# A change to a kernel

A Trainium2 kernel in Tile. Each change is traced through the code before it is run; then its result is given, and at the end why.

## The inputs

From the reference program:

~~~python
D_MODEL = 1024
BATCH = 1
SEQ = 1024
DEPTH = 1
D_HY = D_MODEL
HY_ORDER = 2
HY_SHORT_CONV = 3
HY_EMB_DIM = 33
HY_FILTER_HIDDEN = 64
HY_FAST_DECAY_PCT = 0.3
HY_SLOW_DECAY_PCT = 1.5
HY_DECAY_TARGET = 1e-2
HY_FILTER_OUT_STD = 0.01
HY_COLS = (HY_ORDER + 1) * D_HY
SSD_EXPAND = 2
D_SSM = SSD_EXPAND * D_MODEL
SSD_HEADDIM = 64
SSD_HEADS = D_SSM // SSD_HEADDIM
SSD_GROUPS = 8
SSD_STATE = 128
SSD_CONV = 5
SSD_CHUNK = 128
SSD_CONV_DIM = D_SSM + 2 * SSD_GROUPS * SSD_STATE
SSD_DT_MIN = 1e-3
SSD_DT_MAX = 1e-1
SSD_COLS = D_SSM + SSD_CONV_DIM + 2 * SSD_HEADS
N_BRANCH = 2
GATE_COLS = N_BRANCH * D_MODEL
IN_COLS = HY_COLS + SSD_COLS + GATE_COLS
N_EXPERTS = 64
TOP_K = 8
N_EXPERT_GROUPS = 8
TOPK_GROUPS = 4
D_EXPERT = 256
D_SHARED = 256
ROUTED_SCALE = 2.5
MOE_BLOCK = 128
DN_ALPHA = (2.0 * DEPTH) ** 0.25
DN_BETA = (8.0 * DEPTH) ** -0.25
LN_EPS = 1e-5
RMS_EPS = 1e-5
kernel_name = "hyena_ssd_gated_moe_deepnorm_block"
~~~

The reference program's inputs, by name, type and shape:

~~~text
x: float32 [1, 1024, 1024]
w_in: float32 [1, 1024, 11328]
b_in: float32 [1, 11328]
hy_conv_w: float32 [1, 3, 3072]
hy_conv_b: float32 [1, 3072]
hy_f_w1: float32 [1, 33, 64]
hy_f_b1: float32 [1, 64]
hy_f_freq1: float32 [1, 64]
hy_f_w2: float32 [1, 64, 64]
hy_f_b2: float32 [1, 64]
hy_f_freq2: float32 [1, 64]
hy_f_w3: float32 [1, 64, 64]
hy_f_b3: float32 [1, 64]
hy_f_freq3: float32 [1, 64]
hy_f_w4: float32 [1, 64, 4096]
hy_bias: float32 [1, 2, 1024]
ssd_conv_w: float32 [1, 5, 4096]
ssd_conv_b: float32 [1, 4096]
ssd_dt_bias: float32 [1, 2, 32]
ssd_a_log: float32 [1, 2, 32]
ssd_d: float32 [1, 32]
ssd_norm_w: float32 [1, 2048]
w_hy_branch: float32 [1, 1024, 1024]
w_ssd_branch: float32 [1, 2048, 1024]
w_out: float32 [1, 1024, 1024]
b_out: float32 [1, 1024]
ln1_g: float32 [1, 1024]
ln1_b: float32 [1, 1024]
router_w: float32 [1, 1024, 64]
router_bias: float32 [1, 64]
exp_w_gate: float32 [1, 64, 1024, 256]
exp_w_up: float32 [1, 64, 1024, 256]
exp_w_down: float32 [1, 64, 256, 1024]
sh_w_gate: float32 [1, 1024, 256]
sh_w_up: float32 [1, 1024, 256]
sh_w_down: float32 [1, 256, 1024]
ln2_g: float32 [1, 1024]
ln2_b: float32 [1, 1024]
~~~

## The kernel

This version passes the check below. Parts that the changes do not touch are left out, as marked.

~~~python
import math
from contextlib import ExitStack, contextmanager
import numpy as np
import concourse.bass as bass
import concourse.tile as tile
from concourse import mybir
from concourse._compat import with_exitstack
F32 = mybir.dt.float32
F32R = mybir.dt.float32r
BF = mybir.dt.bfloat16
I32 = mybir.dt.int32
I16 = mybir.dt.int16
AF = mybir.ActivationFunctionType
ALU = mybir.AluOpType
PSUM = bass.MemoryType.PSUM
X_AXIS = mybir.AxisListType.X
P = 128
# ... lines 18 to 20 left out
L = 1024
KT = D // P
ALPHA = 2.0 ** 0.25
def bcast(ap, dims):
    return bass.AP(ap.tensor, ap.offset, dims)
def free(v, dims):
    return bass.AP(v.tensor, v.offset, [list(v.ap[0])] + dims)
# ... lines 28 to 30 left out
class Kern:
# ... lines 32 to 53 left out
    def bank(self, tag="A"):
        return self.psp.tile([P, 512], F32, name="bank" + tag, tag="bank" + tag, bufs=self.pscfg[tag])
    def split(self, src, hi, lo, lo_eng=None, scale=1.0):
        nc = self.nc
        nc.scalar.activation(hi, src, AF.Copy, scale=scale)
        (lo_eng or nc.vector).tensor_tensor(lo, src, hi.bitcast(F32), ALU.subtract)
    def mm3(self, out, sh, sl, mh, ml, first, last):
        mm = self.nc.tensor.matmul
        mm(out, sh, mh, start=first, stop=False)
        mm(out, sh, ml, start=False, stop=False)
        mm(out, sl, mh, start=False, stop=last)
# ... lines 65 to 108 left out
    def load_xt(self, pool, lp):
        nc, a = self.nc, self.a
        self.xt = [None, None]
        for h in (1, 0):
            self.xt[h] = [pool.tile([P, 4, L], F32R, name=f"xt{n}{h}") for n in "hl"]
# ... lines 114 to 119 left out
        for i, t in enumerate(rows):
            for h in range(2):
# ... lines 122 to 125 left out
                src = ps.rearrange("p (j t) -> p j t", t=P)
                self.split(src, *[v[:, :, i * P:(i + 1) * P] for v in self.xt[h]])
# ... lines 128 to 132 left out
    def w_split(self, pool, raw, n=P):
        hi = pool.tile([P, KT, P], F32R, name="whi", bufs=2)
        lo = pool.tile([P, KT, P], F32R, name="wlo", bufs=2)
        self.split(raw[:, :, :n], hi[:, :, :n], lo[:, :, :n], self.nc.gpsimd)
        return hi, lo
    def proj_cm(self, w, n, hook):
        hi, lo = w
        ps = [self.bank()[:n, :], self.bank()[:n, :]]
        mm = self.nc.tensor.matmul
        for k in range(KT):
            hook(k)
            xh, xl = [v[:, k % 4] for v in self.xt[k // 4]]
            for wt, x, f, l in ((hi, xh, 1, 0), (hi, xl, 0, 0), (lo, xh, 0, 1)):
                for h in range(2):
                    mm(ps[h], wt[:, k, :n], x[:, h * 512:(h + 1) * 512],
                       start=(k == 0 and f == 1), stop=(k == KT - 1 and l == 1))
# ... lines 149 to 155 stand in the diff
        t = pool.tile([P, n], F32, name=name, bufs=bufs)
        self.nc.sync.dma_start(t, src.to_broadcast([P, n]) if False else bass.AP(src.tensor, src.offset, [[0, P], [1, n]]))
        return t
    def dt_jobs(self, pool, tmp, tmp2):
        nc, a = self.nc, self.a
        TT, STT, TS = nc.vector.tensor_tensor, nc.vector.scalar_tensor_tensor, nc.vector.tensor_scalar
        cols = [a["b_in"][0, 9216:9280], a["ssd_dt_bias"].rearrange("o d h -> (o d h)")]
        bt = [pool.tile([64, 1], F32, name=f"dtb{i}") for i in range(2)]
        for t, v in zip(bt, cols):
            nc.sync.dma_start(t, bass.AP(v.tensor, v.offset, [[1, 64], [1, 1]]))
        al = self.rowb(pool, a["ssd_a_log"].rearrange("o d h -> o (d h)"), 64, "alog")
        self.drow = self.rowb(pool, a["ssd_d"], 32, "drow")
        ones = pool.tile([P, P], F32, name="onesm")
        nc.vector.memset(ones, 1.0)
        TT(bt[0], bt[0], bt[1], ALU.add)
        nc.scalar.activation(al, al, AF.Exp)
        TS(al, al, -1.0, None, ALU.mult)
        ta = tmp.tile([P, 8, 256], F32, name="zs", bufs=1).rearrange("p a b -> p (a b)")
        tb = tmp2.tile([P, 8, 256], F32, name="st", bufs=1).rearrange("p a b -> p (a b)")
        x, e, s, s2 = [ta[:, i * 512:(i + 1) * 512] for i in range(4)]
        q, av = tb[:, 0:512], tb[:, 512:1024]
        at = tb[:64, 1024:2048]
        def c3(v):
            return v.rearrange("p (c h) -> p c h", h=64)
        def evac(ps):
            raw = ta[:64, 0:L]
            for h in range(2):
                nc.scalar.activation(raw[:, h * 512:(h + 1) * 512], ps[h], AF.Identity, bias=bt[0])
        def chain():
            raw = ta[:64, 0:L]
# ... lines 186 to 190 left out
            nc.scalar.activation(e, e, AF.Exp, scale=-1.0)
            TS(s, e, 2.0, None, ALU.add)
# ... lines 193 to 195 left out
            TS(q, s2, 2.0 / 17, 2.0 / 15, ALU.mult, ALU.add)
            for n in (13, 11, 9, 7, 5, 3, 1):
                TT(q, q, s2, ALU.mult)
                TS(q, q, 2.0 / n, None, ALU.add)
            TT(q, q, s, ALU.mult)
            self.dt = pool.tile([P, 8, 64], F32, name="dt")
            STT(self.dt, c3(x), 0.0, c3(q), ALU.max, ALU.add)
            TT(c3(av), self.dt, bass.AP(al.tensor, al.offset, [list(al.ap[0]), [0, 8], [1, 64]]), ALU.mult)
        def sums():
# ... lines 205 to 209 left out
            psE = self.bank("O")
            nc.tensor.matmul(psE, ones, av, start=True, stop=True)
            self.A, self.eA, self.cdec, self.wst = [pool.tile([P, 8, 64], F32, name=n)
                                                    for n in ("Acs", "eA", "cdec", "wst")]
            nc.scalar.copy(self.A, c3(psA))
            nc.scalar.activation(self.eA, c3(psA), AF.Exp)
            nc.scalar.activation(self.cdec, c3(psE), AF.Exp)
            TT(self.wst, c3(psE), self.A, ALU.subtract)
            nc.scalar.activation(self.wst, self.wst, AF.Exp)
            TT(self.wst, self.wst, self.dt, ALU.mult)
        def atr():
            for h in range(2):
                pt = self.bank("SY"[h])
                for j in range(4):
                    nc.tensor.transpose(pt[:64, j * P:(j + 1) * P], self.A[:, h * 4 + j, :], self.ident)
# ... lines 225 to 230 stand in the diff
        TT, STT, TS = nc.vector.tensor_tensor, nc.vector.scalar_tensor_tensor, nc.vector.tensor_scalar
        GT = nc.gpsimd.tensor_tensor
        S = {}
        def hb(t, c, d, n):
            v = t[:, c, d * 32 + 4 * g:d * 32 + 4 * g + 4]
            return bass.AP(v.tensor, v.offset, [list(v.ap[0]), [1, 4], [0, n]])
        def hq(v):
            return v.rearrange("p (h q) -> p h q", q=64)
        def tr(src, dst, h, tag):
            ps = self.bank(tag)
            for j in range(4):
                c = h * 4 + j
                nc.tensor.transpose(ps[:, j * P:(j + 1) * P], src[:, c * P:(c + 1) * P], self.ident)
            nc.scalar.copy(dst[:, h * 4:h * 4 + 4, :], ps.rearrange("p (j t) -> p j t", t=P))
        def t1():
            S["B"] = pool2.tile([P, 8, P], F32, name="Btok", bufs=1)
            for h in range(2):
                tr(tl["B"], S["B"][:, :, :], h, "SO"[h])
        def t1x():
            S["X"] = pool.tile([P, 8, 256], F32, name="Xtok", bufs=1)
            tr(tl["xs0"], S["X"][:, :, 0:P], 1, "S")
        def t2():
            tr(tl["xs1"], S["X"][:, :, P:256], 1, "O")
            tr(tl["xs0"], S["X"][:, :, 0:P], 0, "S")
            tr(tl["xs1"], S["X"][:, :, P:256], 0, "Y")
            S["xw"] = {}
            for c in range(7, 0, -1):
                weigh(c, 1)
        def weigh(c, d):
            xw = pool.tile([P, 256], F32, name="xw", bufs=7)
            GT(hq(xw), hq(S["X"][:, c, :]), hb(self.wst, c, d, 64), ALU.mult)
            S["xw"][d, c] = xw
        def states():
            S["st"] = pool2.tile([P, 8, 256], F32, name="st", bufs=1)
# ... lines 265 to 273 stand in the diff
                ps = self.bank("OSYOSYO"[7 - c])
                nc.tensor.matmul(ps[:, 0:256], S["B"][:, c, :], S["xw"][1, c], start=True, stop=True)
                if c == 7:
                    nc.vector.tensor_copy(st[:, c], ps[:, 0:256])
                else:
                    TT(hq(tf), hq(st[:, c + 1]), hb(self.cdec, c, 1, 64), ALU.mult)
# ... lines 280 to 296 stand in the diff
            S["bcs"] = bcs
        def zs_tr(q):
            if "zs" not in S:
                S["zs"] = pool.tile([P, 8, 256], F32, name="zs", bufs=1)
            for h in range(2):
                tr(tl[f"z{q}"], S["zs"][:, :, q * P:(q + 1) * P], h, "SY"[h])
        def pe1(c):
            tok = slice(c * P, (c + 1) * P)
            cs = self.bank("S")
            nc.tensor.matmul(cs[:, 0:P], tl["B"][:, tok], tl["C"][:, tok], start=True, stop=True)
# ... lines 307 to 314 stand in the diff
            M = S["M"].pop(c)
# ... lines 316 to 380 stand in the diff
            nc.scalar.activation(off[:, 0], yz, AF.Square, accum_out=S["ss"][:, c:c + 1])
        def post1():
            ss = S["ss"]
            TS(ss, ss, 1.0 / 256, 4e-5, ALU.mult, ALU.add)
            S["rs"] = pool.tile([P, 8], F32, name="rs", bufs=2)
            self.rsqrt(S["rs"], ss, pool, 8)
            for c in range(8):
                yz = S["zs"][:, c, :]
                nc.scalar.activation(yz, yz, AF.Copy, scale=S["rs"][:, c:c + 1])
        def post2(q):
            yo = S["zs"][:, :, q * P:(q + 1) * P]
            for h in range(2):
                pt = self.bank("SY"[h])
                for j in range(4):
# ... lines 395 to 401 stand in the diff
            pass
    def rsqrt_steps(self, out, v, pool, n):
        nc = self.nc
        TT, TS = nc.vector.tensor_tensor, nc.vector.tensor_scalar
        t = pool.tile([P, n], F32, name="rsq_t", bufs=2)
        sh = pool.tile([P, n], I32, name="rsq_i", bufs=2)
        TS(sh, v.bitcast(I32), 1, None, ALU.logical_shift_right)
        TS(out.bitcast(I32), sh, -1.0, float(0x5F3759DF), ALU.mult, ALU.add)
        for _ in range(3):
            yield
            TT(t, out, out, ALU.mult)
            TT(t, t, v, ALU.mult)
            yield
            TS(t, t, -0.5, 1.5, ALU.mult, ALU.add)
            TT(out, out, t, ALU.mult)
    def front(self):
        nc, tc, a = self.nc, self.tc, self.a
        self.yss_d = self.scratch("yss", (2048, L))
        self.hy_d = self.scratch("hyc", (3, D, L))
        self.gate_d = self.scratch("gate", (2048, L))
        with ExitStack() as c2:
            c2.enter_context(tc.manual_schedule(engines=MANUAL))
            c2.enter_context(self.psum(A=4, S=1, O=2, Y=1))
            pp = c2.enter_context(tc.tile_pool(name="parp", bufs=1))
            xp = tc.alloc_tile_pool(name="xp", bufs=1, side="right")
            wp = tc.alloc_tile_pool(name="wp", bufs=2, side="right")
# ... lines 428 to 431 left out
            with tc.tile_pool(name="xload", bufs=1) as lp:
# ... lines 433 to 443 left out
                for i, _ in enumerate(xt):
                    if i == 4:
                        ws = {0: self.w_split(wp, raws.pop(0), 64)}
            sp = c2.enter_context(tc.tile_pool(name="sp", bufs=1, reuse_waits="tile"))
            sq = tc.alloc_tile_pool(name="sq", bufs=1)
# ... lines 449 to 451 left out
            units = [("dt", 0)] + [(n, 0) for n in ("xs0", "xs1", "B", "C")]
            start = []
            for g in range(8):
# ... lines 455 to 458 left out
                fill = [(gates if n == "gate" else hy).pop(0) for n in kinds]
                units += [("z0", g), ("z1", g)]
                if g < 7:
                    units += [("xs0", g + 1)] + fill[:2] + [("xs1", g + 1)] + fill[2:] + [("B", g + 1), ("C", g + 1)]
# ... lines 463 to 467 left out
            tl = [dict() for _ in range(8)]
            jobs = [self.ssd_jobs(sp, sq, g, tl[g]) for g in range(8)]
            def chan(kind, i):
# ... lines 471 to 474 left out
                return {"dt": 9216, "B": 7168 + i * P, "C": 8192 + i * P, "hy": i * P, "gate": 9280 + i * P}[kind]
# ... lines 476 to 481 left out
            def split(u):
                if u < len(units):
                    ws[u] = self.w_split(wp, raws.pop(u), width(u))
            def evac(u, ps):
# ... lines 486 to 489 left out
                if kind == "gate":
                    t = wp.tile([P, L], F32, name="accf", bufs=2)
                    for h in range(2):
                        nc.scalar.activation(t[:, h * 512:(h + 1) * 512], ps[h], AF.Tanh, bias=gb[:, i:i + 1], scale=0.5)
                    return t
                brow = chan(kind, i) // P
                if kind in ("z0", "z1"):
                    t, pad = wp.tile([P, L], F32, name="accf", bufs=2), 0
                else:
                    t, pad = wp.tile([P, L + 4], F32, name="pin", bufs=2), (1 if kind == "hy" else 2)
                    nc.gpsimd.memset(t[:, 0:pad], 0.0)
                    nc.gpsimd.memset(t[:, pad + L:pad + L + pad], 0.0)
                for h in range(2):
                    nc.scalar.activation(t[:, pad + h * 512:pad + (h + 1) * 512], ps[h], AF.Identity,
                                         bias=self.pcol(self.c_bin, brow))
                return t
            def post(u, t):
                kind, i = units[u]
                STT = nc.vector.scalar_tensor_tensor
# ... lines 509 to 512 left out
                elif kind == "hy":
                    acc = wp.tile([P, L], F32, name="accf", bufs=2)
                    self.conv(t, acc, 3, [self.pcol(self.c_hcw, k * 24 + i) for k in range(3)], self.pcol(self.c_hcb, i))
                    if i >= 16:
                        v = t[:, 0:L].rearrange("p (q c) -> p q c", q=2)
                        self.fold(acc, v)
                        acc = t[:, 0:L]
                    stores.append((u + 2, lambda: nc.sync.dma_start(self.hy_d[i // 8, i % 8 * P:(i % 8 + 1) * P, :], acc)))
                elif kind in ("z0", "z1"):
                    th = wp.tile([P, L + 4], F32, name="pin", bufs=2)[:, 0:L]
                    nc.scalar.activation(th, t, AF.Tanh, scale=0.5)
                    STT(t, th, 1.0, t, ALU.add, ALU.mult)
                    tl[i][kind] = t
                else:
                    r = (chan(kind, i) - 5120) // P
                    acc = sq.tile([P, L], F32, name="acc" + kind, bufs=1)
                    self.conv(t, acc, 5, [self.hcol(self.c_scw, k * 32 + r) for k in range(5)], self.hcol(self.c_scb, r))
                    tl[i][kind] = acc
                    def silu():
                        th = t[:, 0:L]
                        nc.scalar.activation(th, acc, AF.Tanh)
                        STT(acc, th, 1.0, acc, ALU.add, ALU.mult)
# ... lines 535 to 539 left out
            def at(slot, when, f):
                slots.setdefault(slot, {}).setdefault(when, []).append(f)
            whi = sp.tile([P, 2, 2, 512], F32R, name="Xtok", bufs=1)
            for e in range(2):
                at(0, "begin", lambda e=e: w4[e].send(whi))
                at(1, "begin", lambda e=e: next(w4[e], None))
            def params():
                next(par)
                nc.vector.tensor_scalar(gb, self.par[:, self.c_bgate:self.c_bgate + 16], 0.5, None, ALU.mult)
            at(0, 5, params)
            at(1, 7, dt[1])
            at(start[7] + 11, 3, lambda: next(self.flt))
            at(4, 2, dt[2])
            at(4, 6, dt[3])
            for g in range(8):
                j = jobs[g]
                b = start[g]
                at(b, 7, j["t1"])
                at(b, 7, j["t1x"])
                at(b + 1, 3, j["t2"])
                at(b + 1, "end", j["states"])
                at(b + 2, 1, j["states1"])
# ... lines 562 to 567 stand in the diff
                    at(b + 3 + c, 7, lambda j=j, c=c: j["pe3"](c))
                    at(b + 4 + c, "begin", lambda j=j, c=c: j["side_c"](c))
                at(b + 11, "begin", j["post1"])
                for q in range(2):
                    def f(j=j, q=q, sl=b + 11 + q):
                        j["post2"](q)()
                    at(b + 11 + q, 7 - 6 * q, f)
            def run(slot, when):
                for f in slots.get(slot, {}).get(when, []):
                    f()
            mlp = self.mlp_jobs(dp)
            for i, fs in enumerate(mlp):
                sl = start[i // 2] + (3 if i % 2 == 0 else 7)
                if i % 3 == 0:
                    at(sl - 2, "begin", fs.pop(0))
                for f, (q, w) in zip(fs, ((0, 7), (1, "begin"), (2, "begin"), (3, "begin"), (3, "side"), (4, "begin"))):
                    at(sl + q, w, f)
            pend, late = None, []
            nslot = max(len(units), max(slots) + 1) + 3
            for u in range(nslot):
                load(u + 2)
                split(u + 1)
                while late:
                    late.pop(0)()
                run(u, "begin")
                if u < len(units):
                    ps = self.proj_cm(ws.pop(u), width(u), lambda k: run(u, k))
# ... lines 595 to 621 left out
    def mlp_jobs(self, pool):
        nc, a = self.nc, self.a
        STT, TS = nc.vector.scalar_tensor_tensor, nc.vector.tensor_scalar
        self.S_d = self.scratch("S", (P, 2, L))
        ws, cols, st = [], [], {}
# ... lines 627 to 639 left out
        def job(h, li):
            sl = slice(h * 256, (h + 1) * 256)
            def load():
                z = pool.tile([64, 256], F32, name="fcur", bufs=2)
                nc.sync.dma_start(z[:33], a["c_zt"][:, sl])
                st["cur"] = z
            def mul():
                kin = 33 if li == 0 else 64
                st["ps"] = self.py[:64, 256:512]
                nc.tensor.matmul(st["ps"], ws[li][:kin], st["cur"][:kin], start=True, stop=True)
            def f():
                ps = st["ps"]
                arg = pool.tile([64, 256], F32, name="farg", bufs=1)
                rn = pool.tile([64, 256], F32, name="frn", bufs=1)
                TS(arg, ps, cols[li][:, 0:1], cols[li][:, 1:2], ALU.add, ALU.mult)
                TS(rn, arg, 1.0 / (2 * math.pi), MAG, ALU.mult, ALU.add)
                TS(rn, rn, MAG, None, ALU.subtract)
                for cc in (c1, c2, c3):
                    STT(arg, rn, -cc, arg, ALU.mult, ALU.add)
                TS(arg, arg, PI, -PI, ALU.min, ALU.max)
                nxt = pool.tile([64, 256], F32, name="fcur", bufs=2)
                nc.scalar.activation(nxt, arg, AF.Sin)
                st["cur"] = nxt
                st["nxt"] = nxt
            if li < 2:
                return [load, mul, f] if li == 0 else [mul, f]
            def halves(m):
                def g():
                    src, d = st["nxt"], -1 if m else 1
                    hi = pool.tile([64, 256], F32R, name="farg", bufs=1)
                    lo = pool.tile([64, 256], F32R, name="frn", bufs=1)
                    st["hl"] = hi, lo
                    for o, s0, step, n in ((0, 0, 4, 64), (64, 2, 4, 64), (128, 1, 2, 128)):
                        v = src[:, s0 + (n - 1) * step:s0 + (n - 1) * step + 1] if m else src[:, s0:s0 + 1]
                        v = free(v, [[d * step, n]])
                        nc.scalar.activation(hi[:, o:o + n], v, AF.Copy)
                        nc.vector.tensor_tensor(lo[:, o:o + n], v, hi[:, o:o + n].bitcast(F32), ALU.subtract)
                def store():
# ... lines 678 to 684 left out
                    for t, r in zip(st["hl"], (0, 64)):
# ... lines 686 to 690 left out
    def w4_split(self, pool, e):
        nc, a = self.nc, self.a
        GT = nc.gpsimd.tensor_tensor
        c = slice(e * 512, e * 512 + 512)
        raw = pool.tile([P, 2, 512], F32, name="accf", bufs=2)
        for o in range(2):
            src = a["hy_f_w4"][0, :, o * 2048:(o + 1) * 2048].rearrange("f (d c) -> f d c", d=2)
            nc.sync.dma_start(raw[o * 64:(o + 1) * 64], src[:, :, c])
        whi = yield
        t = pool.tile([P, L + 4], F32, name="pin", bufs=2)[:, 0:L].rearrange("p (d c) -> p d c", d=2)
        nc.vector.tensor_tensor(t[:, 0], raw[:, 0], raw[:, 1], ALU.add)
        nc.vector.tensor_tensor(t[:, 1], raw[:, 0], raw[:, 1], ALU.subtract)
        hi, lo = whi[:, e], raw.bitcast(F32R)
        nc.scalar.activation(hi, t, AF.Copy)
        GT(lo, t, hi.bitcast(F32), ALU.subtract)
# ... lines 706 to 708 left out
    def fold(self, u, sd):
# ... lines 710 to 712 left out
        nc.gpsimd.tensor_tensor(sd[:, 1], rev, u[:, 512:1024], ALU.subtract)
# ... lines 714 to 716 left out
    def hy_prep(self):
# ... lines 718 to 720 left out
        S, w4h, w4l = self.S, self.w4h, self.w4l = [None, None], [None, None], [None, None]
        for m in (1, 0):
            w4h[m] = pool.tile([P, 2, D], F32R, name=f"w4h{m}")
            w4l[m] = pool.tile([64, 2, D], F32R, name=f"w4l{m}")
            S[m] = pool.tile([P, L], F32R, name=f"hS{m}")
# ... lines 726 to 728 left out
        def s_load(m):
            nc.gpsimd.dma_start(S[m], self.S_d[:, m])
            load(m, slice(0, 256))
# ... lines 732 to 736 left out
        for m in range(2):
            load(m, slice(256, D))
    def hyena(self):
        nc, a, tc = self.nc, self.a, self.tc
        self.K_d = self.scratch("K", (2, 4, 4, P, 1024))
        self.yhy_d = self.scratch("yhy", (D, L))
        if True:
# ... lines 744 to 749 left out
            nc.scalar.activation(self.neg[:, 0], self.ident, AF.Copy, scale=-1.0)
# ... lines 751 to 754 left out
    def conv_load(self, part, b, j, pool, tag, bufs):
        t = pool.tile([P, L], F32, name=tag, bufs=bufs)
# ... lines 757 to 769 left out
    def analyse(self, k, j, tag):
        nc = self.nc
        TT, STT = nc.vector.tensor_tensor, nc.vector.scalar_tensor_tensor
# ... lines 773 to 776 left out
        sd = self.folds.pop((k, j))
        los = []
        for q in range(2):
# ... lines 780 to 788 left out
            nc.scalar.activation(hi[:, 0], ps[:, 0], AF.Copy)
            nc.scalar.activation(hi[:, 1], ps[:, 1], AF.Copy, scale=self.sgn if q else 1.0)
            los.append((q, ps, hi, lo))
        def low():
            for q, ps, hi, lo in los:
                if q == 0:
                    nc.tensor.matmul(ps, self.neg[:, 0], hi, start=False, stop=True, skip_group_check=True)
                    nc.scalar.activation(lo, ps, AF.Copy)
                else:
                    for p in range(2):
                        nc.tensor.matmul(ps[:, p], self.neg[:, p], hi[:, p], start=False, stop=p == 1, skip_group_check=True)
                    nc.scalar.activation(lo[:, 0], ps[:, 0], AF.Copy)
                    nc.scalar.activation(lo[:, 1], ps[:, 1], AF.Copy, scale=self.sgn)
        return low
    def hy_filters(self):
        nc, a, tc = self.nc, self.a, self.tc
        TT = nc.vector.tensor_tensor
        prep = self.hy_prep()
        next(prep)
        S, w4h, w4l = self.S, self.w4h, self.w4l
# ... lines 809 to 822 left out
        def gen(i, t, tag="B", lo=nc.gpsimd):
# ... lines 824 to 826 left out
            ch = slice(b * 256, (b + 1) * 256)
            kk[i, t] = kh, kl = [kp.tile([P, 512], F32R, name=n, bufs=10) for n in ("kh", "kl")]
            c0 = slice(t * P, t * P + P)
# ... lines 830 to 838 left out
            TT(kr, p3, bass.AP(d.tensor, d.offset, [list(d.ap[0]), [0, 2], [1, 256]]), ALU.mult)
            self.split(kr.rearrange("p o c -> p (o c)"), kh, kl, lo)
        def prod(i, cos, t0, n, ksl):
            ps = self.bank()
            for t in range(n):
                kh, kl = kk[i, t0 + t]
                self.mm3(ps, cos[:, 0, t, ksl], cos[:, 1, t, ksl], kh, kl, t == 0, t == n - 1)
# ... lines 846 to 858 left out
        for t in range(8):
            gen(0, t, "A", (nc.gpsimd, nc.vector)[t % 2])
        yield
        Fm = self.Fm = self.fp.tile([P, 2, 3, 2, 512], F32R, name="Fm")
        with ExitStack() as cx:
            cx.enter_context(self.psum(A=6, B=2))
            pool = cx.enter_context(tc.tile_pool(name="hf2", bufs=1, reuse_waits="tile"))
            next(prep, None)
            for i, (b, m) in enumerate(steps):
# ... lines 868 to 871 left out
                for kt in range(2):
                    a_, b_ = slice(kt * P, (kt + 1) * P), slice((kt + 2) * P, (kt + 3) * P)
# ... lines 874 to 882 left out
                    TT(ev[1], p0, s2, ALU.subtract)
                    for q, ksl in enumerate((a_, b_)):
                        po = prod(i, coso, 4, 4, ksl)
# ... lines 886 to 889 left out
                        e3, p3 = [v.rearrange("p (o c) -> p o c", o=2) for v in (ev[q], po)]
                        TT(kout[:, :, 0], e3, p3, ALU.add)
                        TT(kout[:, :, 1], e3, p3, ALU.subtract)
# ... lines 893 to 896 left out
                        if len(pend) > 1:
                            pend.pop(0)()
# ... lines 899 to 908 left out
    def hy_convs(self):
        nc, a, tc = self.nc, self.a, self.tc
        TT = nc.vector.tensor_tensor
        GT = nc.gpsimd.tensor_tensor
        mm = nc.tensor.matmul
        def ap(v, dims):
            return bass.AP(v.tensor, v.offset, [list(v.ap[0])] + dims)
        with ExitStack() as cx:
            cx.enter_context(self.psum(A=2, I=2, C=2))
# ... lines 918 to 921 left out
            gts, zs, Z, inv, fw, sto = {}, {}, {}, {}, {}, []
# ... lines 923 to 926 left out
            def fold(k):
# ... lines 928 to 933 left out
                for j, u in enumerate(zs.pop(b)):
                    sd = self.fp.tile([P, L], F32, name="sd", bufs=2).rearrange("p (q c) -> p q c", q=2)
                    self.fold(u, sd)
                    self.folds[k, j] = sd
            def forward(k, kt):
# ... lines 939 to 942 left out
                ksl = slice(kt * P, (kt + 1) * P)
                ps = self.bank2("A")
                for par in range(2):
                    for q in range(2):
# ... lines 947 to 949 left out
                        fy, fs = (ty, ksl) if ty < 3 else (1, slice((kt + 2) % 4 * P, ((kt + 2) % 4 + 1) * P))
                        for mt in range(2):
                            self.mm3(out, Fm[:, 0, fy, mt, fs], Fm[:, 1, fy, mt, fs], sh[:, ty, mt], sl[:, ty, mt],
                                     mt == 0, mt == 1 and not edge)
                        if edge:
                            self.mm3(out, Fm[0:1, 0, 2, 0, ksl], Fm[0:1, 1, 2, 0, ksl], sh[0:1, 2, 0], sl[0:1, 2, 0],
# ... lines 956 to 959 left out
            def combine(k, kt):
                ps, yc = fw.pop((k, kt))
                U = pool.tile([P, 2, 2, 256], F32, name="U", bufs=2)
# ... lines 963 to 969 left out
                TT(ud, x, y, ALU.subtract)
                yield
                K = self.Kt.pop((k, kt))
                M = [pool.tile([P, 2, 2, 256], F32, name=f"M{q}", bufs=1) for q in range(2)]
                u0 = U[:, 0, 0, 0:1]
                ux = ap(u0, [[256, 2], [512, 2], [1, 256]])
                TT(M[0], ux, K, ALU.mult)
                kx = ap(K[:, 1, 0, 0:1], [[-512, 2], [256, 2], [1, 256]])
                TT(M[1], ux, kx, ALU.mult)
                GT(U[:, 0], M[0][:, 0], M[0][:, 1], ALU.add)
                GT(U[:, 1], M[1][:, 0], M[1][:, 1], ALU.subtract)
                def fin():
                    zt = pool.tile([P, 2, 2, 256], F32, name="zt", bufs=1)
                    TT(zt[:, 0], U[:, :, 0], U[:, :, 1], ALU.add)
                    if kt < 2:
                        d0, d1 = U[:, :, 0], U[:, :, 1]
                    else:
                        d0, d1 = ap(U[:, 0, 0, 0:1], [[768, 2], [1, 256]]), ap(U[:, 0, 1, 0:1], [[256, 2], [1, 256]])
                    TT(zt[:, 1], d0, d1, ALU.subtract)
                    for par in range(2):
                        zf = zt[:, par]
                        zh, zl = [pz.tile([P, 2, 256], F32R, name=f"z{n}{par}", bufs=6 + par) for n in "hl"]
                        nc.scalar.activation(zh, zf, AF.Copy)
                        (TT if k == N - 1 and kt > 1 else GT)(zl, zf, zh.bitcast(F32), ALU.subtract)
                        Z[k, kt, par] = zh, zl
                yield fin
            def products(ps, k, j, par, kts):
                cs = slice(j * P, (j + 1) * P)
                for kt in kts:
                    for rq in range(2):
                        zh, zl = [z[:, rq, cs] for z in Z[k, kt, par]]
                        st, en = rq == 0 and kt == 0, rq == 1 and kt == 3
                        if par == 0:
                            c = slice(0, 258) if rq == 0 else slice(258, 514)
# ... lines 1004 to 1012 left out
                        else:
                            mm(out, zh, ih, start=st, stop=False)
                        mm(out, zh, il, start=False, stop=False)
                        mm(out, zl, ih, start=False, stop=en)
            def inverse(k, j, par, ps=None):
# ... lines 1018 to 1034 left out
                else:
                    nc.scalar.copy(g[:, 0:256], ps[:, 0:256])
                    for q in range(2):
                        nc.scalar.activation(ap(g[:, 256 + q:257 + q], [[2, 128]]), ap(ps[:, 256 + q:257 + q], [[2, 128]]),
                                             AF.Copy, scale=2.0 * q - 1.0)
# ... lines 1040 to 1129 left out
    def merge(self):
        nc, a, tc = self.nc, self.a, self.tc
        TT, STT, TS = nc.vector.tensor_tensor, nc.vector.scalar_tensor_tensor, nc.vector.tensor_scalar
        GT = nc.gpsimd.tensor_tensor
# ... lines 1134 to 1136 left out
        p1 = tc.alloc_tile_pool(name="mg", bufs=1, reuse_waits="tile")
# ... lines 1138 to 1225 left out
        with ExitStack() as cx:
            cx.callback(p1.release)
            pool = cx.enter_context(tc.tile_pool(name="mh", bufs=1, reuse_waits="tile"))
            wp = tc.alloc_tile_pool(name="mw", bufs=1, side="right", reuse_waits="tile")
# ... lines 1230 to 1299 left out
            st, mr = {}, {}
            def stats(hf, c):
                if c == 0:
                    st[hf] = pool.tile([P, 4, 4, 6], F32, name="ln_st")
# ... lines 1304 to 1332 left out
            def sh_load(q):
                sh[q] = r = ld()
                if q < 4:
                    v = r.rearrange("p (k c) -> p k c", k=2)
                    for c, nm in enumerate(("sh_w_gate", "sh_w_up")):
                        src = a[nm][0].rearrange("(p j) c -> p j c", p=P)
# ... lines 1339 to 1356 left out
            def sh_h(sg):
                hb = p1.tile([P, 1024], F32R, name="ld", bufs=4)
# ... lines 1359 to 1368 left out
            def rest(hb):
                for t in range(2, 8):
# ... lines 1371 to 1373 left out
                    hb = sh_h(sg)
# ... lines 1375 to 1416 left out
            hb = sh_h(sg)
            for t in range(4, 8):
# ... lines 1419 to 1422 left out
                if t == 4:
                    for _ in sh_down(0, hb):
                        pass
                    hb = sh_h(sg1)
# ... lines 1427 to 1448 left out
    def moe(self):
        nc, a, tc = self.nc, self.a, self.tc
        TT, STT, TS = nc.vector.tensor_tensor, nc.vector.scalar_tensor_tensor, nc.vector.tensor_scalar
        caps = [c for n, c in a.get("prof", CAPS) for _ in range(n)]
        with ExitStack() as cx:
# ... lines 1454 to 1468 left out
            def w_load(p):
# ... lines 1470 to 1472 left out
                eng = nc.gpsimd if q == 2 else nc.sync
# ... lines 1474 to 1495 left out
            def w_lo(p, c=slice(0, 2048)):
                if p >= 192:
                    return
                eng = nc.gpsimd if p % 3 == 2 else nc.vector
# ... lines 1500 to 1509 left out
            def xpose(b):
# ... lines 1511 to 1516 left out
                for h in range(2):
# ... lines 1518 to 1521 left out
                    src = ps.rearrange("p (j t) -> p j t", t=P)[:, :, :n]
# ... lines 1523 to 1633 left out
            st = {}
            def stats(i, h):
                if h == 0:
                    st[i] = pool.tile([P, 2, 6], F32, name="f_st", bufs=2)
# ... lines 1638 to 1702 left out
    def swi_h(self, pool, sg, n, hb=None):
# ... lines 1704 to 1709 left out
        if hb is None:
            hb = pool.tile([P, 2, 2, P], F32R, name="hb", bufs=2)
# ... lines 1712 to 1740 left out
    def both_h(self, pool, sg, n):
# ... lines 1742 to 1747 left out
        hb = pool.tile([P, 2, 2, P], F32R, name="hb", bufs=2)
# ... lines 1749 to 1759 left out
    def overflow_table(self, caps, w):
        nc = self.nc
        TT, STT, TS = nc.vector.tensor_tensor, nc.vector.scalar_tensor_tensor, nc.vector.tensor_scalar
# ... lines 1763 to 1822 left out
    def overflow(self):
        nc, a, tc = self.nc, self.a, self.tc
        mid, aux, misc = free, self.aux, self.misc
        TT, STT, TS = nc.vector.tensor_tensor, nc.vector.scalar_tensor_tensor, nc.vector.tensor_scalar
        RED = nc.vector.tensor_reduce
        tabf_d, tabi_d = self.tabf_d, self.tabi_d
        with tc.tile_pool(name="ovp", bufs=1) as pool:
            n = nc.values_load(self.nover[0:1, 0:1], min_val=0, max_val=64)
            with tc.For_i(0, n) as q:
# ... lines 1832 to 1877 left out
                hb = pool.tile([P, 2, P], F32, name="ov_hb")
# ... lines 1879 to 1895 left out
    def slot_index(self, pool, tb, misc, tag, n, bufs):
        nc = self.nc
        TT, STT, TS = nc.vector.tensor_tensor, nc.vector.scalar_tensor_tensor, nc.vector.tensor_scalar
# ... lines 1899 to 1911 left out
    def slot_tables(self, pool, group, tabs, bufs, ohs=None):
        nc, mid, aux, misc = self.nc, free, self.aux, self.misc
        TT = nc.vector.tensor_tensor
# ... lines 1915 to 1958 left out
    def route(self, psl):
# ... lines 1960 to 1967 left out
        TT, STT, TS = nc.vector.tensor_tensor, nc.vector.scalar_tensor_tensor, nc.vector.tensor_scalar
# ... lines 1969 to 2056 left out
        def ranked(tt_, dst, copy):
            po = self.bank("B")
# ... lines 2059 to 2126 left out
def consts():
# ... lines 2128 to 2152 left out
    def cs(fn, m):
# ... lines 2154 to 2205 left out
~~~

## The check

Each version is built for the chip and then run in the instruction-level simulator with its race detector on. The run must end, and the outputs must be finite and agree with the reference within bounds. A version can fail by a data race, a semaphore race, a deadlock, NaN or inf, wrong values, a read of memory that it has not written, or a refusal by the build. The simulator fills memory that was never written with NaN and refuses most reads of bytes that still belong to an earlier tile. Tile gives a tile its slot at its first write; tiles of one tag take their slots in the order in which the code first writes them, while other ready work may be reordered; a deadlock over slots is found when the kernel is built.

## Change 1, to the kernel above

~~~diff
--- before.py
+++ after.py
@@ -149,7 +149,7 @@
         return ps
     def conv(self, pin, acc, taps, wcols, bcol):
         nc = self.nc
-        nc.vector.tensor_scalar(acc, pin[:, 0:L], wcols[0], bcol, ALU.mult, ALU.add)
+        nc.scalar.activation(acc, pin[:, 0:L], AF.Identity, bias=bcol, scale=wcols[0])
         for k in range(1, taps):
             nc.vector.scalar_tensor_tensor(acc, pin[:, k:k + L], wcols[k], acc, ALU.mult, ALU.add)
     def rowb(self, pool, src, n, name, bufs=1):
@@ -225,6 +225,7 @@
                 nc.vector.tensor_copy(at[:, h * 512:(h + 1) * 512], pt[:64, :])
             self.at_d = self.scratch("at", (64, L))
             nc.sync.dma_start(self.at_d, at)
+            TS(self.A, self.A, -1.0, None, ALU.mult)
         return evac, chain, sums, atr
     def ssd_jobs(self, pool, pool2, g, tl):
         nc, a = self.nc, self.a
@@ -265,9 +266,14 @@
             S["tf"] = pool.tile([P, 256], F32, name="tf", bufs=1)
             back(7, 3)
             weigh(0, 0)
+            weigh(1, 0)
             load_bc(0)
             S["ss"] = pool.tile([P, 8], F32, name="ss", bufs=2)
             S["off"], S["py"], S["M"] = {}, {}, {}
+            S["y"] = pool.tile([P, 8, 256], F32, name="yt", bufs=1)
+            y4, x4 = [v.rearrange("p c (h q) -> p h c q", q=64) for v in (S["y"], S["X"])]
+            for h in range(4):
+                nc.scalar.activation(y4[:, h], x4[:, h], AF.Copy, scale=self.drow[:, 4 * g + h:4 * g + h + 1])
         def back(c0, c1):
             st, tf = S["st"], S["tf"]
             for c in range(c0, c1, -1):
@@ -280,17 +286,8 @@
                     TT(st[:, c], tf, ps[:, 0:256], ALU.add)
         def states1():
             back(3, 0)
-            c_split(0)
-            S["R"] = pool2.tile([P, 2, 512], F32R, name="sR", bufs=1)
-            r_split(S["R"], S["st"][:, 1], 1, nc.vector)
-        def c_split(c):
-            S["c"] = pool.tile([P, 2, P], F32R, name="Chl", bufs=2)
-            self.split(tl["C"][:, c * P:(c + 1) * P], S["c"][:, 0], S["c"][:, 1], nc.vector)
-        def r_split(R, src, d, eng):
-            v = slice(d * 256, d * 256 + 256)
-            self.split(src, R[:, 0, v], R[:, 1, v], eng)
         def load_bc(c):
-            bcs = pool2.tile([P, 2, 4, P], F32, name="bcs", bufs=2)
+            bcs = pool2.tile([P, 2, 4, P], F32, name="bcs", bufs=1)
             for d in range(2):
                 s = self.at_d[d * 32 + 4 * g, c * P:(c + 1) * P]
                 nc.sync.dma_start(bcs[:, d], bass.AP(s.tensor, s.offset, [[0, P], [L, 4], [1, P]]))
@@ -307,8 +304,10 @@
             if c < 7:
                 nc.tensor.matmul(cs[:, P:P + 256], S["B"][:, c, :], S["xw"][0, c], start=True, stop=True)
             po = self.bank("O")
-            v = slice(0 if c > 0 else 256, 512 if c < 7 else 256)
-            self.mm3(po[:, v], S["c"][:, 0], S["c"][:, 1], S["R"][:, 0, v], S["R"][:, 1, v], True, True)
+            if c > 0:
+                nc.tensor.matmul(po[:, 0:256], tl["C"][:, tok], S["sF"], start=True, stop=True)
+            if c < 7:
+                nc.tensor.matmul(po[:, 256:512], tl["C"][:, tok], S["st"][:, c + 1], start=True, stop=True)
             S["cs"], S["off"][c] = cs, po
         def pe3(c):
             py = self.py = self.bank("Y")
@@ -316,65 +315,54 @@
             for h in range(4):
                 nc.tensor.matmul(py[:, h * 64:(h + 1) * 64], M[:, h], S["X"][:, c, h * 64:(h + 1) * 64], start=True, stop=True)
             S["py"][c] = py
+        def side_e(c):
+            E = S["E"] = pool.tile([P, 2, 4, P], F32, name="Em", bufs=1)
+            bcs = S["bcs"]
+            for d in range(2):
+                for h in range(4):
+                    j = d * 32 + 4 * g + h
+                    nc.scalar.activation(E[:, d, h], bcs[:, d, h], AF.Exp, bias=self.A[:, c, j:j + 1])
+            if c < 7:
+                load_bc(c + 1)
         def side_a(c):
             cs = S["cs"]
+            if c < 7:
+                if c == 0:
+                    S["sF"] = pool.tile([P, 256], F32, name="sF", bufs=2)
+                    nc.vector.tensor_copy(S["sF"], cs[:, P:P + 256])
+                else:
+                    tf = pool.tile([P, 256], F32, name="tf", bufs=1)
+                    TT(hq(tf), hq(S["sF"]), hb(self.cdec, c, 0, 64), ALU.mult)
+                    TT(S["sF"], tf, cs[:, P:P + 256], ALU.add)
             cbm = pool.tile([P, 2, P], F32, name="cbm", bufs=1)
             v = cs[:, 0:P]
             TT(cbm, bass.AP(v.tensor, v.offset, [list(v.ap[0]), [0, 2], [1, P]]), self.mask, ALU.mult)
-            if c < 7:
-                sF = pool.tile([P, 256], F32, name="sF", bufs=2) if c == 0 else S["sF"]
-                S["R"] = pool2.tile([P, 2, 512], F32R, name="sR", bufs=1)
-                if c == 0:
-                    nc.vector.tensor_copy(sF, cs[:, P:P + 256])
-                else:
-                    tf = pool.tile([P, 256], F32, name="tf", bufs=1)
-                    TT(hq(tf), hq(S["sF"]), hb(self.cdec, c, 0, 64), ALU.mult)
-                    TT(sF, tf, cs[:, P:P + 256], ALU.add)
-                S["sF"] = sF
-                r_split(S["R"], sF, 0, nc.vector)
-                if c < 6:
-                    r_split(S["R"], S["st"][:, c + 2], 1, nc.vector)
-                c_split(c + 1)
-            E = pool.tile([P, 4, P], F32, name="Em", bufs=2)
-            bcs = S["bcs"]
-            TT(E, bcs[:, 0], hb(self.A, c, 0, P), ALU.subtract)
-            for h in range(4):
-                j = 4 * g + h
-                STT(E[:, h], bcs[:, 1, h], self.A[:, c, 32 + j:33 + j], E[:, h], ALU.subtract, ALU.min)
-            nc.scalar.activation(E, E, AF.Exp)
-            W = pool.tile([P, 4, P], F32, name="Wm", bufs=2)
-            W2 = pool.tile([P, 4, P], F32, name="Wm2", bufs=1)
-            for h in range(4):
-                j = 4 * g + h
-                nc.gpsimd.tensor_scalar(W[:, h], cbm[:, 0], self.dt[:, c, j:j + 1], 0.0, ALU.mult, ALU.add)
-                nc.gpsimd.tensor_scalar(W2[:, h], cbm[:, 1], self.dt[:, c, 32 + j:33 + j], 0.0, ALU.mult, ALU.add)
-            GT(W, W, W2, ALU.add)
-            S["W"], S["E"] = W, E
-            dv = self.drow[:, 4 * g:4 * g + 4]
-            y = pool.tile([P, 256], F32, name="yt", bufs=2)
-            GT(hq(y), hq(S["X"][:, c, :]), bass.AP(dv.tensor, dv.offset, [list(dv.ap[0]), [1, 4], [0, 64]]), ALU.mult)
-            S["y", c] = y
-            if c < 6:
-                weigh(c + 1, 0)
-            if c < 7:
-                load_bc(c + 1)
+            W = S["W"] = pool.tile([P, 2, 4, P], F32, name="Wm", bufs=2)
+            for d in range(2):
+                for h in range(4):
+                    j = d * 32 + 4 * g + h
+                    nc.scalar.activation(W[:, d, h], cbm[:, d], AF.Copy, scale=self.dt[:, c, j:j + 1])
+            E = S["E"]
+            TT(E[:, 0], E[:, 0], E[:, 1], ALU.min)
+            if c < 5:
+                weigh(c + 2, 0)
         def side_b(c):
             W = S["W"]
-            TT(W, W, S["E"], ALU.mult)
-            S["M"][c] = W
+            TT(W[:, 0], W[:, 0], W[:, 1], ALU.add)
+            TT(W[:, 0], W[:, 0], S["E"][:, 0], ALU.mult)
+            S["M"][c] = W[:, 0]
         def side_c(c):
-            py, po, y, zs = S["py"].pop(c), S["off"].pop(c), S.pop(("y", c)), S["zs"]
+            py, po, zs = S["py"].pop(c), S["off"].pop(c), S["zs"]
+            y = S["y"][:, c, :]
             off = pool.tile([P, 2, 256], F32, name="off", bufs=1)
+            d0, d1 = 1 if c == 0 else 0, 1 if c == 7 else 2
+            e = self.eA[:, c, 4 * g:4 * g + 4]
+            e = bass.AP(e.tensor, e.offset + 32 * d0, [list(e.ap[0]), [32, d1 - d0], [1, 4], [0, 64]])
             p4 = po.rearrange("p (d h q) -> p d h q", d=2, q=64)
             o4 = off.rearrange("p d (h q) -> p d h q", q=64)
-            for d in range(2):
-                if (d == 0 and c == 0) or (d == 1 and c == 7):
-                    continue
-                TT(o4[:, d], p4[:, d], hb(self.eA, c, d, 64), ALU.mult)
+            TT(o4[:, d0:d1], p4[:, d0:d1], e, ALU.mult)
             TT(y, y, py[:, 0:256], ALU.add)
-            for d in range(2):
-                if (d == 0 and c == 0) or (d == 1 and c == 7):
-                    continue
+            for d in range(d0, d1):
                 TT(y, y, off[:, d], ALU.add)
             yz = zs[:, c, :]
             TT(yz, y, yz, ALU.mult)
@@ -395,7 +383,7 @@
                     nc.tensor.transpose(pt[:, j * P:(j + 1) * P], S["zs"][:, h * 4 + j, q * P:(q + 1) * P], self.ident)
                 nc.scalar.activation(yo[:, h * 4:h * 4 + 4], pt.rearrange("p (j t) -> p j t", t=P), AF.Copy, scale=self.pcol(self.c_norm, 2 * g + q))
             return lambda: nc.sync.dma_start(self.yss_d[g * 256 + q * P:g * 256 + (q + 1) * P, :].rearrange("p (j t) -> p j t", t=P), yo)
-        return dict(states1=states1, t1x=t1x, t1=t1, t2=t2, states=states, zs_tr=zs_tr, pe1=pe1, pe3=pe3, side_a=side_a, side_b=side_b,
+        return dict(states1=states1, t1x=t1x, t1=t1, t2=t2, states=states, zs_tr=zs_tr, pe1=pe1, pe3=pe3, side_e=side_e, side_a=side_a, side_b=side_b,
                     side_c=side_c, post1=post1, post2=post2)
     def rsqrt(self, out, v, pool, n):
         for _ in self.rsqrt_steps(out, v, pool, n):
@@ -562,6 +550,7 @@
                 for q in range(2):
                     at(b + 2 + q, 3, lambda j=j, q=q: j["zs_tr"](q))
                 for c in range(8):
+                    at(b + 2 + c, "begin", lambda j=j, c=c: j["side_e"](c))
                     at(b + 2 + c, 4, lambda j=j, c=c: j["pe1"](c))
                     at(b + 2 + c, "side", lambda j=j, c=c: j["side_a"](c))
                     at(b + 2 + c, "side", lambda j=j, c=c: j["side_b"](c))
~~~

### Trace

1. Hunks, in order.
- `conv`: the first tap moves from VectorE to `nc.scalar.activation(acc, ..., AF.Identity, bias=bcol, scale=wcols[0])`; touches tags "accf", "accxs0" and the like.
- `atr`: adds `TS(self.A, self.A, -1.0, ...)` after the store of `at`.
- `states`: adds `weigh(1, 0)`, and `S["y"]` [P,8,256] in tag "yt" with bufs=1, filled by four ScalarE copies.
- `states1`, `c_split`, `r_split`: the F32R splits go, with tags "sR" and "Chl". "bcs" goes from 2 buffers to 1.
- `pe1`: `mm3` becomes one or two fp32 matmuls into the halves of bank "O".
- `side_e`: new; writes "Em" [P,2,4,P] with bufs=1 and issues the next `load_bc`.
- `side_a`, `side_b`: state update first, "Wm" becomes [P,2,4,P], "Wm2" goes, Exp now comes before the min.
- `side_c`: one multiply over `d0:d1`, and y from `S["y"]`.
- The job dict and one `at(b + 2 + c, "begin", ...)`.

2. `conv`. Does the ScalarE form compute the same? The old line gave pin*w0 + b. ACTIVATE computes func(scale*in + bias), as the Trainium skill's ScalarE page states, with [128,1] pointer operands allowed. `pcol`/`hcol` already served as [P,1] scalars. The next line reads and rewrites acc on VectorE, a cross-engine dependency that Tile orders. The slot for acc is now first written from ScalarE, at the same place in the code, so the order of first writes within each tag is unchanged. No reader of an old acc is moved behind it.

3. Sign of `self.A`. Who reads it? `sums` uses it in `TT(self.wst, c3(psE), self.A, ALU.subtract)` before `atr`. `eA` and `cdec` come from PSUM. In `atr` the transposes read the positive copy first, so `at_d` holds +A. The only later printed reader is `bias=self.A[:, c, j:j + 1]`, giving exp(bcs - A). The old code subtracted A too. The signs agree.

4. `weigh` and tag "xw" with 7 buffers. `t2` writes (1,7)..(1,1), filling all seven. `back(7, 3)` consumes 7, 6, 5, 4. Then `weigh(0, 0)` takes the slot of (1,7) and `weigh(1, 0)` that of (1,6), both already read by matmuls issued earlier. Slot b+2: `states1` consumes 3, 2, 1 at k=1. `side_a(0)` then takes (1,5) for chunk 2, `side_a(1)` takes (1,4), and `side_a(4)` takes (1,1) for chunk 6. `pe1(c)` for c=0..6 needs (0,c). With `if c < 5: weigh(c + 2, 0)` all of 0..6 exist, each at least one trip ahead. No cycle.

5. `S["y"]`. Is X complete when it is read? `t1x` at (b,7) writes chunks 4..7 of half one, and `t2` at (b+1,3) writes the rest. `states` runs at (b+1,"end"). `y4[:, h]` is [P,8,64] over (c,q), and `x4` is the same view, so the per-partition scale `drow[4g+h]` matches the old broadcast. The single slot is last read by `side_c(7)` at (b+11,"begin"). The next group writes at (b'+1,"end"). The units printed for a group are z0, z1, xs0, xs1, B, C plus fill. The fill counts and `start` are left out, but `post1` at b+11 and "Xtok" with bufs=1, rewritten at (b',7) after `pe3(7)` at (b+10,7), already need a comparable spacing. An overlap would also need b' below b+10.

6. "bcs" with one buffer. Group trip 0: `load_bc(0)` at (b+1,"end"); `side_e(0)` at (b+2,"begin") reads it in eight Exp instructions and only then calls `load_bc(1)`. Trip 3 does the same with chunk 4. Trip 7 loads nothing, because of `if c < 7`. Every old tile has its last reader before the new first write in code, so the DMA waits on ScalarE work that is itself free to run. No deadlock. `S["bcs"]` is fetched before the reload replaces it.

7. "Em" with one buffer: written by `side_e(c)` at (b+2+c,"begin"), read in `side_a(c)` and `side_b(c)` of the same slot's "side", while `side_e(c+1)` is at the next slot's "begin". Even if "side" follows the matmuls, it is within slot b+2+c. The code of the side dispatch is left out, but the order e, a, b is also the order of registration.

8. "Wm" with 2 buffers: W(c) is kept as `S["M"][c] = W[:, 0]`, shape [P,4,P], so `M[:, h]` in `pe3` is [P,128] as before. `pe3(c)` runs at (b+3+c,7), and W(c+2) starts at the side of b+4+c. The slot is free. All eight copies write W in full before `side_b` adds its halves.

9. `pe1` states. c=0: only the backward half runs, with `S["st"][:, 1]`, produced by `states1` at k=1 before k=4. c=3: forward `S["sF"]` holds chunks 0..2 after `side_a(2)`, backward is `st[:, 4]`. c=7: only forward. The old R for c+1 took `st[:, c + 2]`, the same index. In-place `sF` is overwritten in `side_a(c)` after `pe1(c)` has read it, an ordered write after read. All operands are fp32 in SBUF, K=128 and N=256.

10. Does the second start=True in the same bank spoil the first half? The Trainium skill's PSUM page says `first_mm` clears bits, not data, over the bank. Neither half accumulates further, so both results stand.

11. `side_c`. c=0: d0,d1 = 1,2, e starts at +32, p4 is [1,4,64]. c=4: 0,2, step 32 over two directions. c=7: 0,1. The unwritten half of po is never read. There is one PSUM input per instruction. The adds cover `range(d0, d1)`, the halves just written.

12. Exp before min. Can the masked side overflow? For t<s the forward difference is positive, up to the chunk's sum of dt*exp(a_log). With steps near 0.1 (`SSD_DT_MAX`) and a decay rate around 16 this reaches about 200, beyond fp32 exp's range of 88, so E[:,0] may hold +inf. The input draw is left out. The reverse direction is non-positive at the same element, so `TT(E[:, 0], E[:, 0], E[:, 1], ALU.min)` keeps the finite one, and exp is monotone, so the value equals the old exp(min). The inf is never multiplied: W meets E only in `side_b`, after the min. Only a check on intermediate values would object, and the stated check asks for finite outputs. This stays a possible trouble, not a demonstrated one.

13. Space per partition. sp: yt +6 KiB, Wm/Wm2 +2 KiB, Chl -2 KiB, Em unchanged, so +6. sq: bcs -4, sR -4, so -8. The net is -2 KiB, and the full total cannot be formed.

14. Weighing. Slots, indices, signs and state order all close. The riskiest new access is the Exp in `side_e` over a single-buffered "bcs" and "Em": its order closes with `load_bc(c + 1)` placed after the reads, its overflow with the min before `side_b`. The forecast is a pass, with inf on the way as the remaining doubt.

Verdict before the run: it passes the check (chance of passing: 77 in 100).

### Result

The version produced NaN or inf.

~~~text
NonfiniteError: dt.float32@bcs_918_set+640:[[1024, 128], [1, 128]]_acted has 2725 nonfinite elements, 16.632080078125%
~~~

## Trying a fix

Step 12 found this fault, but let inf on the way pass. In `bcs`, offset 640 is 5·128, hence d=1, h=1: the backward direction, where step 12 named the forward one. The message counts 2725 of 128·128 Exp results nonfinite. The min must precede Exp.

~~~diff
--- before.py
+++ after.py
@@ -322,5 +322,5 @@
                 for h in range(4):
                     j = d * 32 + 4 * g + h
-                    nc.scalar.activation(E[:, d, h], bcs[:, d, h], AF.Exp, bias=self.A[:, c, j:j + 1])
+                    nc.scalar.activation(E[:, d, h], bcs[:, d, h], AF.Identity, bias=self.A[:, c, j:j + 1])
             if c < 7:
                 load_bc(c + 1)
@@ -345,4 +345,5 @@
             E = S["E"]
             TT(E[:, 0], E[:, 0], E[:, 1], ALU.min)
+            nc.scalar.activation(E[:, 0], E[:, 0], AF.Exp)
             if c < 5:
                 weigh(c + 2, 0)
~~~

`side_e` now writes finite differences, and Exp sees only the smaller of the two directions, which is at most zero up to rounding, as in the kernel before the change. No tile or byte is added. The in-place Exp waits for the min and precedes `side_b`, so one more exchange between VectorE and ScalarE arises without a cycle. The first stop may have hidden a later fault in the single-buffered tiles or the new state products. Chance of passing: 83 in 100.

The patched version passed the check.

The run confirms that taking the min before the Exp passes the check; the patched version was not run on a chip. It cures the overflow, since Exp now sees only the decaying side. That this side is at most zero rests on the sums that fill `psA`, whose lines are left out; the pass agrees with it. The eight ScalarE passes stay, now as Identity, and all tiles stay; the one Exp runs as a ninth pass in `side_a`, between the min and `side_b`, so Exp leaves "begin". Clamping each difference at zero in `side_e` before its Exp would likely also serve, so it is not strictly so that the min must precede Exp.

## Why change 1 failed

The simulator checks each activation's result, so a later `ALU.min` in `side_a` cannot excuse an overflow in `side_e`; that rule comes from the message, which names an Exp's result and not an output. Before the change, `ALU.min` in the `STT` line bounded the exponent ahead of `nc.scalar.activation(E, E, AF.Exp)`.

On a chip (not run) harm is unlikely: exp is monotone, and the later min would likely keep the finite value.

The trace in hindsight. Step 12 went wrong at its end. It set the inf aside with "the stated check asks for finite outputs", although the check also lists "NaN or inf" as a failure in its own right. Step 14 then took the overflow as closed by "the min before `side_b`" and left inf on the way as a remaining doubt.

Step 12 also followed only the forward direction. The mirrored difference in `E[:, 1]` can overflow in the same way.

The removed lines gave the sign: they ended in `ALU.min` and only then ran Exp, so one of the two exponents was not meant to be exponentiated. The input scale was partly printed through `SSD_DT_MAX` and `SSD_CHUNK`; the decay rate of 16 was an assumption. The −2 KiB of step 13 recounts correctly, and the patched version leaves it unchanged.

To carry over. When a change moves an Exp ahead of the min or mask that bounded its argument, work out the largest argument on the discarded side too. Treat an intermediate inf as a failure under a check that tests each activation's result, even where a later min discards it.
